# A change to a kernel

A Trainium2 kernel in Tile for eight cores. Each change is traced through the code before it is run; then its result is given, and at the end why.

## The inputs

From the reference program:

~~~python
D_MODEL = 1024
BATCH = 1
SEQ = 512
DEPTH = 2
GRID_W = 64
CTX_LEN = 256
ATTN_HEAD_DIM = 64
ATTN_HEADS = 8
ATTN_KV_HEADS = 2
ATTN_Q_PER_KV = ATTN_HEADS // ATTN_KV_HEADS
ATTN_WIDTH = ATTN_HEADS * ATTN_HEAD_DIM
ATTN_KV_WIDTH = ATTN_KV_HEADS * ATTN_HEAD_DIM
Q_BLOCK = 128
ROPE_THETA = 10000.0
ROPE_AXIS_DIM = ATTN_HEAD_DIM // 2
GLA_HEADS = 4
GLA_DK = 64
GLA_DV = 128
GLA_K_WIDTH = GLA_HEADS * GLA_DK
GLA_V_WIDTH = GLA_HEADS * GLA_DV
GLA_GATE_RANK = 16
GLA_GATE_TEMP = 16.0
GLA_CHUNK = 64
SGU_GROUPS = 4
SGU_CHUNK = 128
SGU_WIDTH = 512
SGU_GROUP_DIM = SGU_WIDTH // SGU_GROUPS
DEEPNORM_ALPHA = (2 * DEPTH) ** 0.25
DEEPNORM_BETA = (8 * DEPTH) ** -0.25
EPS = 1e-6
SPLIT_SIZES = (
    ATTN_WIDTH, ATTN_KV_WIDTH, ATTN_KV_WIDTH, ATTN_WIDTH,
    GLA_K_WIDTH, GLA_K_WIDTH, GLA_V_WIDTH, GLA_GATE_RANK, GLA_GATE_RANK,
    GLA_V_WIDTH,
    SGU_WIDTH, SGU_WIDTH, SGU_WIDTH,
    D_MODEL, D_MODEL, D_MODEL,
)
PROJ_WIDTH = sum(SPLIT_SIZES)
def setup_float32(seed: int = 0) -> dict:
    key = jax.random.key(0)
    ks = iter(jax.random.split(key, 32))
    def nrm(shape, s):
        return jax.random.normal(next(ks), shape, jnp.float32) * s
    L, D = DEPTH, D_MODEL
    return {
        "x": nrm((BATCH, SEQ, D), 1.0),
        "c": nrm((BATCH, D), 1.0),
        "ctx": nrm((BATCH, CTX_LEN, D), 1.0),
        "c_ctx": nrm((D,), 1.0),
        "w_ada": nrm((L, D, 3 * D), 0.5 * D ** -0.5),
        "b_ada": nrm((L, 3 * D), 0.02),
        "w_in": nrm((L, D, PROJ_WIDTH), D ** -0.5),
        "attn_q_norm": 1.0 + nrm((L, ATTN_HEAD_DIM), 0.02),
        "attn_k_norm": 1.0 + nrm((L, ATTN_HEAD_DIM), 0.02),
        "gla_a2_f": nrm((L, GLA_GATE_RANK, GLA_K_WIDTH), GLA_GATE_RANK ** -0.5),
        "gla_ab_f": nrm((L, GLA_K_WIDTH), 0.1),
        "gla_a2_b": nrm((L, GLA_GATE_RANK, GLA_K_WIDTH), GLA_GATE_RANK ** -0.5),
        "gla_ab_b": nrm((L, GLA_K_WIDTH), 0.1),
        "gla_o_norm": 1.0 + nrm((L, GLA_DV), 0.02),
        "sgu_ln_g": 1.0 + nrm((L, SGU_WIDTH), 0.02),
        "sgu_ln_b": nrm((L, SGU_WIDTH), 0.02),
        "sgu_w": nrm((L, SGU_GROUPS, SGU_CHUNK, SGU_CHUNK), SGU_CHUNK ** -0.5),
        "sgu_b": 1.0 + nrm((L, SGU_GROUPS, SGU_CHUNK), 0.02),
        "w_br_attn": nrm((L, ATTN_WIDTH, D), ATTN_WIDTH ** -0.5 * DEEPNORM_BETA),
        "w_br_gla": nrm((L, GLA_V_WIDTH, D), GLA_V_WIDTH ** -0.5 * DEEPNORM_BETA),
        "w_br_sgu": nrm((L, SGU_WIDTH, D), SGU_WIDTH ** -0.5 * DEEPNORM_BETA),
        "w_out": nrm((L, D, D), D ** -0.5 * DEEPNORM_BETA),
        "post_ln_g": 1.0 + nrm((L, D), 0.02),
        "post_ln_b": nrm((L, D), 0.02),
    }
def setup_float32(seed=0):
    import zlib
    import numpy as np
    out = dict(_drawn_inputs(seed))
    spreads = {}
    factors = {'ctx': 8.0,
     'c_ctx': 8.0,
     'b_ada': 8.0,
     'attn_q_norm': 8.0,
     'attn_k_norm': 8.0,
     'gla_a2_f': 8.0,
     'gla_ab_f': 8.0,
     'gla_a2_b': 8.0,
     'gla_ab_b': 8.0,
     'gla_o_norm': 64.0,
     'sgu_ln_g': 130.654,
     'sgu_ln_b': 119.783,
     'sgu_b': 125.952,
     'w_br_attn': 8.0}
    for name, (base, spread) in spreads.items():
        noise = np.random.default_rng([zlib.crc32(name.encode()), seed]).standard_normal(out[name].shape)
        drawn = base * np.exp(spread * noise) if base else spread * noise
        out[name] = __import__('jax').numpy.asarray(drawn.astype(out[name].dtype))
    for name, factor in factors.items():
        out[name] = (out[name] * factor).astype(out[name].dtype)
    return out
def setup_inputs():
    return {k: jnp.asarray(v).astype(jnp.bfloat16) for k, v in setup_float32(0).items()}
~~~

## The kernel

This version passes the check below. Parts that the changes do not touch are left out, as marked.

~~~python
import ml_dtypes
import numpy as np
import concourse.bass as bass
from concourse import mybir
AF = mybir.ActivationFunctionType
ALU = mybir.AluOpType
AX = mybir.AxisListType.X
BF = mybir.dt.bfloat16
F32 = mybir.dt.float32
GRP = [list(range(8))]
ALPHA = 4 ** 0.25
EPS = 1e-6
NLV = 7
def input_shard_spec():
    ax = ("core_a", "core_b", "hbm")
    return {"w_ada": (None, None, ax), "b_ada": (None, ax)}
def _gla_consts():
    P = 128
    M = np.zeros((9, P, P), np.float32)
    s = np.arange(P)[:, None]
    t = np.arange(P)[None, :]
    M[0] = s > t
# ... lines 23 to 63 left out
def _static_consts():
    P = 128
# ... lines 66 to 83 left out
def kernel(tc, ins, outs):
    nc = tc.nc
    V, S, T, PL, SY = nc.vector, nc.scalar, nc.tensor, nc.gpsimd, nc.sync
# ... lines 87 to 90 left out
    NB = dirb_np.shape[2]
# ... lines 92 to 97 left out
    with ExitStack() as es:
# ... lines 99 to 102 left out
        def PS():
            return pp.tile([128, 512], F32, name="ps", tag="ps")
        def PSB():
            return pp.tile([128, 1024], BF, name="psb", tag="ps")
# ... lines 107 to 111 left out
        cc = cp.tile([128, 2, 8], BF, name="cc")
# ... lines 113 to 115 left out
        def load_ada(l):
            wada.append(wp.tile([128, 8, 384], BF, name="wada%d" % l, tag="wada"))
            SY.dma_start(out=wada[l][:], in_=ins["w_ada"][l].rearrange("(p k) c -> p k c", k=8))
        load_ada(0)
        rows = cp.tile([33, 384], BF, name="brow")
        for l in range(2):
            S.dma_start(out=rows[32 * l:32 * l + 1, :], in_=ins["b_ada"][l:l + 1, :])
        csb = cp.tile([128, 544], BF, name="csb")
        S.dma_start(out=csb[:], in_=c_sb[:, :])
# ... lines 125 to 130 left out
        small = cp.tile([33, 512], BF, name="small")
        gap = [cp.tile([16, 2, 64], BF, name="gap%d" % l) for l in range(2)]
        sguw = [cp.tile([128, 128], BF, name="sguw%d" % l) for l in range(2)]
        gqk_bc = [cp.tile([128, 2, 64], BF, name="gqkb%d" % l) for l in range(2)]
        dirb = cp.tile([128, NB], BF, name="dirb")
        dirf = cp.tile([128, 20], F32, name="dirf")
        tab = cp.tile([128, 4, 2, 64], F32, name="tab")
        def load_win1(l):
# ... lines 139 to 142 left out
            d["z"] = wp.tile([128, 8, 64], BF, name="wz%d" % l, tag="wz")
            d["af"] = wp.tile([128, 8, 16], BF, name="waf%d" % l, tag="waf")
# ... lines 145 to 150 left out
        def load_win2(l, gate=None):
            d = wl[l]
            v = d["v"]
            w = d["w"] = wp.tile([128, 8, 640], BF, name="w%d" % l, tag="w")
            d["gqk"] = wp.tile([128, 8, 2, 64], BF, name="wgqk%d" % l, tag="wgqk")
            if gate is not None:
                PL.tensor_copy(w[0:1, 0, :], gate[0:1, 0:640])
                PL.tensor_copy(d["gqk"][0:1, 0].rearrange("p a b -> p (a b)"), gate[0:1, 0:128])
            for i in range(2):
                SY.dma_start(out=d["gqk"][:, :, i, :], in_=v[:, :, bass.ds(hd * 64 + 1280 + 256 * i, 64)])
            SY.dma_start(out=w[:, :, 320:384], in_=v[:, :, bass.ds(kvh * 64 + 512, 64)])
            SY.dma_start(out=w[:, :, 0:64], in_=v[:, :, bass.ds(pid * 64, 64)])
            if l == 0:
                SY.dma_start(out=dirb[:], in_=c_dirb[bass.ds(dr * 128, 128), :])
            SY.dma_start(out=w[:, :, 128:256], in_=v[:, :, bass.ds(hd * 128 + 1792, 128)])
            SY.dma_start(out=w[:, :, 256:320], in_=v[:, :, bass.ds(kvh * 64 + 640, 64)])
            SY.dma_start(out=w[:, :, 64:128], in_=v[:, :, bass.ds(pid * 64 + 768, 64)])
            for i in range(4):
                SY.dma_start(out=w[:, :, 384 + 64 * i:448 + 64 * i], in_=v[:, :, bass.ds(pid * 64 + 2336 + 512 * i, 64)])
        def load_gt(l, gate=None):
            d = wl[l]
            d["gt"] = wp.tile([128, 8, 384], BF, name="wgt%d" % l, tag="wgt")
            if gate is not None:
                PL.tensor_copy(d["gt"][0:1, 0, :], gate[0:1, 0:384])
            SY.dma_start(out=d["gt"][:], in_=d["v"][:, :, bass.ds(pid * 384 + 4384, 384)])
        def load_small(l):
            sm = small[32 * l:32 * l + 1, :]
            SY.dma_start(out=gqk_bc[l][:, 0, :], in_=ins["attn_q_norm"][l].partition_broadcast(128))
            SY.dma_start(out=gqk_bc[l][:, 1, :], in_=ins["attn_k_norm"][l].partition_broadcast(128))
            SY.dma_start(out=sguw[l][:], in_=ins["sgu_w"][l].rearrange("g t s -> (g t) s")[bass.ds(hd * 128, 128), :])
            SY.dma_start(out=sm[:, 128:256], in_=ins["gla_o_norm"][l:l + 1, :])
            SY.dma_start(out=sm[:, 256:320], in_=ins["sgu_ln_g"][l:l + 1, bass.ds(pid * 64, 64)])
            SY.dma_start(out=sm[:, 320:384], in_=ins["sgu_ln_b"][l:l + 1, bass.ds(pid * 64, 64)])
            SY.dma_start(out=sm[:, 384:512], in_=ins["sgu_b"][l].rearrange("g t -> (g t)").unsqueeze(0)[:, bass.ds(hd * 128, 128)])
        SY.dma_start(out=dirf[:], in_=c_dirf[bass.ds(dr * 128, 128), :])
        load_win1(0)
        xq = [ap.tile([128, 3, 1024], BF, name="xin%d" % t, tag="QE" if t == 0 else "KE") for t in range(2)]
# ... lines 188 to 201 left out
        xres = cp.tile([96, 1024], BF, name="xres", tag="xres")
        SY.dma_start(out=xres[0:64, :], in_=ins["x"][0][bass.ds(pid * 64, 64), :])
        SY.dma_start(out=xres[64:96, :], in_=ins["ctx"][0][bass.ds(pid * 32, 32), :])
        lnrow = cp.tile([16, 128], BF, name="lnrow")
# ... lines 206 to 211 left out
        def load_merge(l, gate=None):
            a = ins["w_br_attn"][l].rearrange("(r p) c -> p r c", p=64)
            s = ins["w_br_sgu"][l].rearrange("(r p) c -> p r c", p=64)
            g = ins["w_br_gla"][l].rearrange("(r p) c -> p r c", p=128)
            o = ins["w_out"][l].rearrange("(r p) c -> p r c", p=128)
            wAS[l] = wp.tile([128, 8, 1024], BF, name="wAS", tag="wAS")
            wG[l] = wp.tile([128, 4, 1024], BF, name="wG", tag="wG")
            wOl[l] = wp.tile([128, 8, 1024], BF, name="wO", tag="wO")
            if gate is not None:
                for w in (wAS[l], wG[l], wOl[l]):
                    PL.tensor_copy(w[0:1, :, 0:1], gate[0:1, 0:w.shape[1], 0:1])
                PL.tensor_copy(wAS[l][64:65, :, 0:1], gate[64:65, :, 0:1])
            for i in range(2):
                SY.dma_start(out=wG[l][:, 2 * i:2 * i + 2, :], in_=g[:, 2 * i:2 * i + 2, :])
            for i in range(2):
                SY.dma_start(out=wAS[l][0:64, 4 * i:4 * i + 4, :], in_=a[:, 4 * i:4 * i + 4, :])
                SY.dma_start(out=wAS[l][64:128, 4 * i:4 * i + 4, :], in_=s[:, 4 * i:4 * i + 4, :])
            for i in range(4):
                SY.dma_start(out=wOl[l][:, 2 * i:2 * i + 2, :], in_=o[:, 2 * i:2 * i + 2, :])
            lnbc.append([cp.tile([128, 512], BF, name="lnbc%d%d" % (l, j)) for j in range(2)])
            for j, nm in enumerate(("post_ln_g", "post_ln_b")):
                for h in range(2):
                    SY.dma_start(out=lnbc[l][j][64 * h:64 * h + 64, :], in_=ins[nm][l][512 * h:512 * h + 512].partition_broadcast(64))
        onesb = cp.tile([128, 128], BF, name="onesb")
        V.memset(onesb[:], 1.0)
        meanb = cp.tile([128, 128], BF, name="meanb")
        V.memset(meanb[:], 1.0 / 128.0)
        nhalf = cp.tile([128, 16], F32, name="nhalf")
        PL.memset(nhalf[:], -0.5)
        epsc = cp.tile([128, 1], F32, name="epsc")
        PL.memset(epsc[:], EPS)
        th = cp.tile([128, 16], F32, name="cth")
        ccf = cc[:].rearrange("p c k -> p (c k)")
        S.activation(th[:], ccf, AF.Tanh, scale=0.5)
        scs = cp.tile([128, 16], F32, name="scs")
        V.scalar_tensor_tensor(scs[:], th[:], 1.0, ccf, op0=ALU.add, op1=ALU.mult)
        sc = cp.tile([128, 2, 8], BF, name="sc")
        V.tensor_scalar(sc[:].rearrange("p c k -> p (c k)"), scs[:], 0.5, None, op0=ALU.mult)
        def a2a(c, dst, src, sem):
            c.remote_dma_broadcast_einops(dst, src, remote_sem=sem, rearrange="R p S f -> S p R f")
        def ada_stage(l):
            ps = PS()
            for j in range(3):
                o = ps[:, 2 * j:2 * j + 2]
                for k in range(8):
                    T.matmul(o, lhsT=wada[l][:, k, 128 * j:128 * j + 128], rhs=sc[:, :, k], start=(k == 0), stop=False)
                T.matmul(o, lhsT=rows[32 * l:32 * l + 1, 128 * j:128 * j + 128], rhs=onesb[32 * l:32 * l + 1, 0:2], start=False, stop=True)
            mine = cp.tile([128, 6], F32, name="adam%d" % l)
            V.tensor_copy(mine[:], ps[:, 0:6])
            al = cp.tile([128, 8, 6], F32, name="adaa%d" % l)
            return mine, al
        def gather(items):
            with tc.collective(replica_groups=GRP, shared_outs=[d_ for d_, _ in items], sems=len(items)) as c:
                for (d_, s_), sem in zip(items, c.sems):
                    c.remote_dma_broadcast_einops(d_, s_, remote_sem=sem, repeat="R p f -> S p R f")
                for (d_, s_), sem in zip(items, c.sems):
                    c.wait_inc(sem, 16, acquire=[d_])
        def ada_post(l, al):
            a = al[:].rearrange("p r (j c) -> p (r j) c", c=2)
            s1 = cp.tile([128, 8, 2], F32, name="s1_%d" % l)
            V.tensor_scalar(s1[:].rearrange("p k c -> p (k c)"), a[:, 8:16, :].rearrange("p k c -> p (k c)"), 1.0, None, op0=ALU.add)
            return dict(shift=a[:, 0:8, :], s1=s1, a=a)
        def run(g):
            for _ in g:
                pass
        def gate_rows(l, ad):
            gb = cp.tile([128, 8, 2], BF, name="gb_%d" % l)
# ... lines 279 to 283 left out
            gr = cp.tile([2, 1024], BF, name="gr_%d" % l, tag="row")
            V.tensor_copy(gr[:], pr[0:2, :])
            yield
            if l == 0:
                gt = cp.tile([96, 1024], BF, name="gate_0")
                for h in range(2):
                    pg = PS()
                    T.matmul(pg[0:96, :], lhsT=selT, rhs=gr[:, 512 * h:512 * h + 512], start=True, stop=True)
                    S.copy(gt[:, 512 * h:512 * h + 512], pg[0:96, :])
            else:
                gt = cp.tile([128, 512], BF, name="gate_1")
                pg = PS()
                for h in range(2):
                    T.matmul(pg[64 * h:64 * h + 64, :], lhsT=onesb[0:1, 0:64], rhs=gr[0:1, 512 * h:512 * h + 512], start=True, stop=True)
                S.copy(gt[:], pg[:])
            ad["gate"] = gt
        def prep_z(l):
            d = wl[l]
            a2 = cp.tile([16, 64], BF, name="a2_%d" % l)
            tmp = cp.tile([16, 64], F32, name="a2t_%d" % l)
            V.tensor_scalar(tmp[:], gap[l][:, 0, :], mF[0:16, :], None, op0=ALU.mult)
            V.scalar_tensor_tensor(a2[:], gap[l][:, 1, :], mB[0:16, :], tmp[:], op0=ALU.mult, op1=ALU.add)
            ab = cp.tile([1, 64], BF, name="ab_%d" % l)
            tb = cp.tile([1, 64], F32, name="abt_%d" % l)
            V.tensor_scalar(tb[:], small[32 * l:32 * l + 1, 0:64], mF[0:1, :], None, op0=ALU.mult)
            V.scalar_tensor_tensor(ab[:], small[32 * l:32 * l + 1, 64:128], mB[0:1, :], tb[:], op0=ALU.mult, op1=ALU.add)
            pt = PSB()
            for k in range(8):
                T.transpose(pt[0:16, 128 * k:128 * k + 128], d["af"][:, k, :], ident)
            yield
            at = cp.tile([16, 1024], BF, name="at_%d" % l, tag="row")
            V.tensor_copy(at[:], pt[0:16, :])
            yield
            pz = PS()
            for k in range(8):
                T.matmul(pz[:, 64 * k:64 * k + 64], lhsT=at[:, 128 * k:128 * k + 128], rhs=a2[:], start=True, stop=True)
            S.copy(d["z"][:].rearrange("p k c -> p (k c)"), pz[:])
            d["ab"] = ab
        def prep_small(l):
# ... lines 323 to 327 left out
            onc = cp.tile([128, 1], F32, name="onc%d" % l)
# ... lines 329 to 331 left out
            wsT = cp.tile([128, 128], BF, name="wsT%d" % l)
# ... lines 333 to 336 left out
            rs = cp.tile([33, 128], BF, name="rs%d" % l)[b1]
# ... lines 338 to 343 left out
            gB = cp.tile([128, 2, 64], F32, name="gB%d" % l)
            V.tensor_scalar(gB[:].rearrange("p a b -> p (a b)"), p2[:, 0:128], 0.5, None, op0=ALU.mult)
            d.update(onc=onc, gB=gB, wsT=wsT)
        def prep_rope(l):
# ... lines 348 to 350 left out
            At = cp.tile([128, 4, 2, 64], F32, name="At%d" % l, tag="At")
            Bs = cp.tile([128, 4, 2, 64], F32, name="Bs%d" % l, tag="Bs")
# ... lines 353 to 363 left out
        def hilo_w(l, ad):
# ... lines 365 to 367 left out
            for c in (1, 0):
                wf = ap.tile([128, 8, 128], F32, name="wf%d" % c, tag="wf%d" % c)
                hi = wp.tile([128, 8, 128], BF, name="whi%d" % c)
                lo = wp.tile([128, 8, 128], BF, name="wlo%d" % c)
# ... lines 372 to 377 left out
            s4 = ap.tile([128, 8, 4], BF, name="s4")
            def rows_():
                V.tensor_copy(s4[:, :, 0:2], ad["shift"])
                V.tensor_tensor(s4[:, :, 2:4], ad["shift"], s4[:, :, 0:2], op=ALU.subtract)
                pr = PS()
                for k in range(8):
                    T.matmul(pr[0:4, 0:128], lhsT=s4[:, k, :], rhs=wqk[:, k], start=(k == 0), stop=(k == 7))
                rh = ap.tile([4, 2, 128], BF, name="rh")
                V.tensor_copy(rh[:, 0, :], pr[0:4, 0:128])
                V.tensor_tensor(rh[:, 1, :], pr[0:4, 0:128], rh[:, 0, :], op=ALU.subtract)
                res["rh"] = rh
            return res, rows_
        def layer(l, hT, ad, xT=None, early=None, pre=None, pre2=None, mid=None, after=None, arrived=None):
# ... lines 391 to 393 left out
            qt0 = 2 if last else 0
            p0 = qt0 // 2
            nq = 6 - qt0
            nt = 64 if last else 96
            prs_q = range(p0, 3)
            def tokT(t, k):
                return hT[:, k, 128 * t:128 * t + 128]
            zab = ap.tile([128, 384], F32, name="zab")
            zmn = ap.tile([128, 384], F32, name="zmn", tag="Y1")
            ze = ap.tile([128, 384], F32, name="ze", tag="ym")
            g = ap.tile([128, 6, 64], BF, name="g")
            zps = []
            def st_z(ts):
                if not zps:
                    tc.keep_in_program_order(S.preload_act_table_set("natural_log_exp_and_others"))
                    zps.append(PS())
                ps = zps[0]
                for t in ts:
                    o = ps[:, 64 * t:64 * t + 64]
                    for k in range(8):
                        T.matmul(o, lhsT=tokT(t, k), rhs=d["z"][:, k, :], start=(k == 0), stop=False)
                    T.matmul(o, lhsT=onesb[0:1, 0:128], rhs=d["ab"][:], start=False, stop=True)
                if ts[-1] != 5:
                    return
                S.activation(zab[:], ps[:, 0:384], AF.Abs)
                S.activation(ze[:], zab[:], AF.Exp, scale=-1.0)
                V.tensor_scalar(zmn[:], ps[:, 0:384], 0.0, None, op0=ALU.min)
                S.activation(zab[:], ze[:], AF.Ln, bias=1.0)
                V.tensor_tensor(g[:].rearrange("p t c -> p (t c)"), zmn[:], zab[:], op=ALU.subtract)
            qT = ap.tile([128, 3, 128], BF, name="qT")
            kT = ap.tile([128, 3, 128], BF, name="kT")
            def st_gqk(*cs):
                for c in cs:
                    ps = PS()
                    a, b = (0, 256) if c else (256, 768)
                    for k in range(8):
                        T.matmul(ps[:, 0:b - a], lhsT=d["gqk"][:, k], rhs=hT[:, k, a:b], start=(k == 0), stop=(k == 7))
                    pv = ps[:, 0:b - a].rearrange("p (q a t) -> p q a t", a=2, t=128)
                    ds_ = slice(0, 1) if c else slice(1, 3)
                    for par in range(2):
                        V.tensor_copy(kT[64 * par:64 * par + 64, ds_, :], pv[64:128, :, par, :])
                        if not (last and c):
                            S.copy(qT[64 * par:64 * par + 64, ds_, :], pv[0:64, :, par, :])
            vt = ap.tile([128, 6, 192], BF, name="vt")
            tga = ap.tile([128, 2, 128], F32, name="tga")
            sag = ap.tile([128, 6, 64], BF, name="sag")
            def st_main(p):
                ps = PS()
                c0 = 128 if (last and p == 0) else 64
                pv = ps[:].rearrange("p (i c) -> p i c", i=2)
                for i in range(2):
                    for k in range(8):
                        T.matmul(pv[:, i, c0 - 64:256], lhsT=tokT(2 * p + i, k), rhs=w[:, k, c0:320], start=(k == 0), stop=(k == 7))
                S.copy(vt[:, 2 * p:2 * p + 2, :], pv[:, :, 64:256])
                if c0 == 64:
                    S.activation(tga[:, :, 0:64], pv[:, :, 0:64], AF.Tanh, scale=0.5)
                    V.scalar_tensor_tensor(sag[:, 2 * p:2 * p + 2, :], tga[:, :, 0:64], 1.0, pv[:, :, 0:64], op0=ALU.add, op1=ALU.mult)
            bns = ap.tile([128, 6, 6], F32, name="bns")
            svb = ap.tile([128, 6, 64], F32, name="svb")
            sub = ap.tile([128, 6, 64], BF, name="sub")
            ggt = ap.tile([128, 6, 64], BF, name="ggt")
            us = ap.tile([128, 6, 64], BF, name="us")
            tgg = ap.tile([128, 2, 64], F32, name="tgg")
            tgs = ap.tile([128, 2, 64], F32, name="tgs")
            sgt = ap.tile([128, 2, 64], F32, name="sgt")
            if last:
                V.memset(bns[:, 0:2, :], 0.0)
            def st_g2(p):
# ... lines 462 to 472 left out
                S.activation(tgs[:], pv[:, :, 192:256], AF.Tanh, scale=0.5)
                V.scalar_tensor_tensor(ggt[:, tt, :], tgg[:], 1.0, pv[:, :, 0:64], op0=ALU.add, op1=ALU.mult)
                V.scalar_tensor_tensor(sgt[:], tgs[:], 1.0, pv[:, :, 192:256], op0=ALU.add, op1=ALU.mult)
                PL.tensor_tensor(us[:, tt, :], sub[:, tt, :], sgt[:], op=ALU.mult)
            bna = ap.tile([128, 8, 36], F32, name="bna", tag="bna")
            YT = ap.tile([128, 6, 128], BF, name="YT")
            vn = ap.tile([128, 6, 64], BF, name="vn")
            def st_sgu():
                mv = ap.tile([128, 6, 2], F32, name="mv")
                for t in range(qt0, 6):
                    V.bn_aggr(mv[:, t, :], bna[:, :, 6 * t:6 * t + 6])
                rv_ = ap.tile([128, 6], F32, name="rvar")
                V.tensor_scalar(rv_[:, qt0:6], mv[:, qt0:6, 1], EPS, None, op0=ALU.add)
                PL.tensor_tensor(rv_[:, qt0:6], rv_[:, qt0:6], nhalf[:, 0:nq], op=ALU.pow)
                for t in range(qt0, 6):
                    PL.tensor_scalar(vn[:, t, :], svb[:, t, :], mv[:, t, 0:1], rv_[:, t:t + 1], op0=ALU.subtract, op1=ALU.mult)
                ug = ap.tile([128, 2, 6, 64], BF, name="ug", tag="tga2")
                for i in range(2):
                    PL.tensor_tensor(ug[:, i, qt0:6], us[:, qt0:6], d["gB"][:, i:i + 1, :].to_broadcast([128, nq, 64]), op=ALU.mult)
                yield
                ps = PS()
                o = ps[:, 64 * qt0:384]
                ov = o.rearrange("p (t c) -> p t c", c=64)
                T.matmul(o, lhsT=d["wsT"][:], rhs=vn[:, qt0:6, :], start=True, stop=True)
                ym = ap.tile([128, 6, 64], BF, name="ym", tag="ym")
                V.tensor_tensor(ym[:, qt0:6], ov, ug[:, 0, qt0:6], op=ALU.mult)
                V.tensor_tensor(YT[:, qt0:6, 64:128], ym[:, qt0:6], ug[:, 1, qt0:6], op=ALU.add)
            E = ap.tile([128, 3, 9, 128], BF, name="E")
            QE = ap.tile([128, 3, 8, 128], BF, name="QE", tag="QE")
            KE = ap.tile([128, 3, 8, 128], BF, name="KE", tag="KE")
            def st_E(p):
                only_end = last and p == 0
                for cb in range(1 if only_end else 3):
                    n = 128 if only_end else 384
                    ps = PS()
                    for par in range(2):
                        T.matmul(ps[64 * par:64 * par + 64, 0:n], lhsT=g[:, 2 * p + par, :], rhs=cM[:, 384 * cb:384 * cb + n], start=True, stop=True)
                    S.activation(E[:, p, 3 * cb:3 * cb + n // 128, :], ps[:, 0:n].rearrange("p (a t) -> p a t", t=128), AF.Exp)
                ne = 1 if only_end else 8
                V.tensor_tensor(KE[:, p, 0:ne, :], E[:, p, 0:ne, :], kT[:, p, :].unsqueeze(1).to_broadcast([128, ne, 128]), op=ALU.mult)
                if not only_end:
                    V.tensor_tensor(QE[:, p, :, :], E[:, p, 1:9, :], qT[:, p, :].unsqueeze(1).to_broadcast([128, 8, 128]), op=ALU.mult)
            LS = ap.tile([128, 18, 64], BF, name="LS")
            def st_A():
                psA = PS()
                for par in range(2):
                    for m in range(6):
                        T.matmul(psA[64 * par:64 * par + 64, 0:18], lhsT=g[:, m, :], rhs=cBt[:, m, par, :], start=(m == 0), stop=(m == 5))
                A = ap.tile([128, 18], F32, name="A")
                S.activation(A[:], psA[:, 0:18], AF.Exp)
                PL.tensor_tensor(A[:], A[:], avm, op=ALU.mult)
                PL.tensor_tensor(LS[:], i2s.unsqueeze(1).to_broadcast([128, 18, 64]), A[:].unsqueeze(2).to_broadcast([128, 18, 64]), op=ALU.mult)
            U = ap.tile([128, 3, 128], BF, name="U")
            def st_U():
                pk = PSB()
                for p in range(3):
                    T.transpose(pk[:, 128 * p:128 * p + 128], KE[:, p, 0, :], ident)
                kend = ap.tile([128, 3, 128], BF, name="kend")
                V.tensor_copy(kend[:].rearrange("p a b -> p (a b)"), pk[:, 0:384])
                yield
                pU = PS()
                for p in range(3):
                    for par in range(2):
                        T.matmul(pU[64 * par:64 * par + 64, 128 * p:128 * p + 128], lhsT=kend[:, p, 64 * par:64 * par + 64], rhs=vt[:, 2 * p + par, 0:128], start=True, stop=True)
                S.copy(U[:].rearrange("p a b -> p (a b)"), pU[:, 0:384])
            Sin = ap.tile([128, 3, 128], BF, name="Sin")
            def st_S():
                pS = PS()
                for ch in range(qt0, 6):
                    prs = [0] if ch < 2 else [0, 1, 2]
                    o = pS[64 * (ch % 2):64 * (ch % 2) + 64, 128 * (ch // 2):128 * (ch // 2) + 128]
                    for i, pr in enumerate(prs):
                        T.matmul(o, lhsT=LS[:, 3 * ch + pr, :], rhs=U[:, pr, :], start=(i == 0), stop=(i == len(prs) - 1))
                S.copy(Sin[:, p0:3, :], pS[:, 128 * p0:384].rearrange("p (a t) -> p a t", t=128))
            mk = ap.tile([128, 6, 288], BF, name="mk")
            red = ap.tile([128, 6, 32], BF, name="red")
# ... lines 549 to 552 left out
                def kk(lv, a, n):
                    return KE[b:b + 64, p, 1 + lv, a:a + n]
                def qq(lv, a, n):
                    return QE[b:b + 64, p, lv, a:a + n]
# ... lines 557 to 569 left out
            rt = ap.tile([128, 6, 2, 32], BF, name="rt")
            def st_red(p):
                cs = slice(2 * p, 2 * p + 2)
                m5 = mk[:, cs, 128:288].rearrange("p c (l i) -> p c l i", l=5)
                PL.tensor_tensor(rt[:, cs], m5[:, :, 0:2, :], m5[:, :, 2:4, :], op=ALU.add)
                PL.tensor_tensor(red[:, cs], rt[:, cs, 0, :], rt[:, cs, 1, :], op=ALU.add)
                PL.tensor_tensor(red[:, cs], red[:, cs], m5[:, :, 4, :], op=ALU.add)
                for j in range(4):
                    a = 32 * j
                    V.tensor_tensor(mk[a:a + 32, cs, a:a + 32], mk[a:a + 32, cs, a:a + 32], red[a:a + 32, cs, :], op=ALU.add)
            Y2 = ap.tile([128, 8, nt], BF, name="Y2", tag="Y2")
            Y2v = Y2[:].rearrange("p (q a i) t -> p q a i t", q=2, a=2)
            def st_glao(par):
                ps = PS()
                b = 64 * par
                for p in prs_q:
                    ch = 2 * p + par
                    o = ps[:, 128 * p:128 * p + 128]
                    T.matmul(o, lhsT=Sin[b:b + 64, p, :], rhs=QE[b:b + 64, p, 7, :], start=True, stop=False)
                    T.matmul(o, lhsT=vt[:, ch, 0:128], rhs=mk[:, ch, 0:128], start=False, stop=True)
                if not last:
                    S.copy(Y2[:, 4 * par:4 * par + 4, 64:96], ps[:, 0:128].rearrange("p (s t) -> p s t", s=4))
                S.copy(Y2v[:, :, par, :, 0:64], ps[:, 128:384].rearrange("p (q i t) -> p q i t", q=2, i=2))
            kH = ap.tile([128, 768], BF, name="kH")
            kL = ap.tile([64, 768], BF, name="kL")
            qA = ap.tile([128, 768], BF, name="qA")
            if not last:
                hl, hl_rows = early
            def st_qk(p):
# ... lines 599 to 619 left out
                ss = ap.tile([128, 2, 2], F32, name="ss", tag="ss%d" % p)
                jk = ap.tile([128, 64], F32, name="jk")
# ... lines 622 to 626 left out
                rst = ap.tile([128, 2, 2], F32, name="rst", tag="rst%d" % p)
                PL.tensor_tensor(rst[:, :, w0:2], sv, nhalf[:, 0:2 * nw].rearrange("p (a b) -> p a b", a=2), op=ALU.pow)
                r = ap.tile([128, 2, 2, 64], F32, name="r", tag="r%d" % (p % 2))
                if p == 0:
                    V.tensor_tensor(r[:, :, w0:2], pv[:, :, w0:2], gqk_bc[l][:, w0:2, :].unsqueeze(1).to_broadcast([128, 2, nw, 64]), op=ALU.mult)
                else:
                    t2 = ap.tile([128, 2, 2, 64], F32, name="t2", tag="t2%d" % (p % 2))
# ... lines 634 to 643 left out
                HL = ap.tile([128, 2, 2, 2, 64], BF, name="HL", tag="HL%d" % (p % 2))
# ... lines 645 to 665 left out
            sm_ = ap.tile([128, 6, 2], F32, name="sm")
            nm = ap.tile([128, 6], F32, name="nm")
            mx = ap.tile([128, 6, 2], F32, name="mx")
# ... lines 669 to 671 left out
            def st_sc(t):
                qs = slice(128 * t, 128 * t + 128)
                segs = [(0, 256)] if t < 2 else [(0, 512), (512, 768)]
                P = Pall[:, t % 2, :]
# ... lines 676 to 686 left out
                for i, (a, b) in enumerate(segs):
                    S.activation(P[:, a:b], pss[i][:, 0:b - a], AF.Exp, bias=nm[:, t:t + 1], accum_out=sm_[:, t, i:i + 1])
                return P
            def st_pT(t, P):
                n = 2 if t < 2 else 6
                pt = PSB()
                for j in range(n):
                    T.transpose(pt[:, 128 * j:128 * j + 128], P[:, 128 * j:128 * j + 128], ident)
                PT = Pall[:, 2 + t % 2, :]
                V.tensor_copy(PT[:, 0:128 * n], pt[:, 0:128 * n])
                rr = ap.tile([128, 1], F32, name="rr", tag="rr%d" % t)
                V.tensor_scalar(rr[:], sm_[:, t, 0:1], sm_[:, t, 1:2], 2.0, op0=ALU.add, op1=ALU.mult)
                V.reciprocal(rr[:], rr[:])
                return t, PT, rr, n
            def st_pv(t, PT, rr, n):
                po = PS()
                for j in range(n):
                    T.matmul(po[:, 0:64], lhsT=PT[:, 128 * j:128 * j + 128], rhs=vt[:, j, 128:192], start=(j == 0), stop=(j == n - 1))
                V.scalar_tensor_tensor(YT[:, t, 0:64], po[:, 0:64], rr[:], sag[:, t, :], op0=ALU.mult, op1=ALU.mult)
            GG = ap.tile([64, 8, nt], BF, name="GG", tag="GG")
            GT = ap.tile([128, 8, 3, nt], BF, name="GT", tag="GT")
            def st_gate(j, c):
                n = 256 if c else 512
                tk = slice(64, 96) if c else slice(0, 64)
                pg = PS()
                a = 0 if c else 256
                for k in range(8):
                    T.matmul(pg[:, 0:n], lhsT=d["gt"][:, k, 128 * j:128 * j + 128], rhs=hT[:, k, a:a + n], start=(k == 0), stop=(k == 7))
                tg = ap.tile([128, 512], BF, name="tgt", tag="tgt%d" % (j % 2))
                S.activation(tg[:, 0:n], pg[:, 0:n], AF.Tanh, scale=0.5)
                V.tensor_scalar(GT[:, :, j, tk], tg[:, 0:n].rearrange("p (s t) -> p s t", s=8), 0.5, 0.5, op0=ALU.mult, op1=ALU.add)
            def st_ggT():
                pt = PSB()
                for t in range(qt0, 6):
                    T.transpose(pt[0:64, 128 * t:128 * t + 128], ggt[:, t, :], ident)
                S.copy(GG[:, :, 0:64], pt[0:64, 256:768].rearrange("p (s t) -> p s t", s=8))
                if not last:
                    S.copy(GG[:, :, 64:96], pt[0:64, 0:256].rearrange("p (s t) -> p s t", s=8))
            def st_Y1():
                pt = PSB()
                for t in range(qt0, 6):
                    T.transpose(pt[:, 128 * t:128 * t + 128], YT[:, t, :], ident)
                V.tensor_copy(Y1[:, :, 0:64], pt[:, 256:768].rearrange("p (s t) -> p s t", s=8))
                if not last:
                    S.copy(Y1[:, :, 64:96], pt[:, 0:256].rearrange("p (s t) -> p s t", s=8))
            gates = [(j, c) for j in range(3) for c in ((0,) if last else (0, 1))]
            def fill(n=1):
                for _ in range(n):
                    if gates:
                        st_gate(*gates.pop(0))
            GR = ap.tile([128, 8, 3, nt], BF, name="GR", tag="GR")
            GGR = ap.tile([64, 8, nt], BF, name="GGR", tag="GGR")
            YR1 = ap.tile([128, 8, nt], BF, name="YR1", tag="YR1")
            YR2 = ap.tile([128, 8, nt], BF, name="YR2", tag="YR2")
# ... lines 741 to 796 left out
            Pall = ap.tile([128, 4, 768], BF, name="Pall", tag="E")
# ... lines 798 to 803 left out
            for t in range(qt0, 6):
                P = st_sc(t)
# ... lines 806 to 825 left out
            gg = ap.tile([128, 4, nt], BF, name="gg", tag="qT")
# ... lines 827 to 830 left out
            og = ap.tile([128, 4, nt], BF, name="og", tag="kT")
            V.tensor_tensor(og[:], y2v[:, 0], y2v[:, 1], op=ALU.add)
            osq = ap.tile([128, 4, nt], BF, name="osq", tag="kend")
# ... lines 834 to 837 left out
            orr = ap.tile([128, 384], F32, name="orr", tag="zab")
# ... lines 839 to 842 left out
            Y1 = ap.tile([128, 8, nt], BF, name="Y1", tag="Y1")
            st_Y1()
            a2a(c, YR1[:], Y1[:], sems[3])
            yg = ap.tile([128, 4, nt], BF, name="yg", tag="U")
            V.tensor_tensor(yg[:], og[:], orr[:, 0:4 * nt].rearrange("p (h t) -> p h t", h=4), op=ALU.mult)
            macc = ap.tile([128, 8, nt], F32, name="macc", tag="wf0")
            mb = ap.tile([128, 8, nt], BF, name="mb", tag="kH")
            mt = ap.tile([128, 8, nt], F32, name="mt", tag="wf1")
            mt2 = ap.tile([128, 8, nt], F32, name="mt2", tag="mk")
            c.wait_inc(sems[2], 16, acquire=[GR[:]])
            pv = lambda x: x[:, 0:4 * nt].rearrange("p (j t) -> p j t", j=4)
            for hf in range(2):
                fs = slice(4 * hf, 4 * hf + 4)
                pc = PS()
                for i in range(4):
                    cs = slice(128 * (4 * hf + i), 128 * (4 * hf + i) + 128)
                    for h in range(4):
                        T.matmul(pc[:, nt * i:nt * i + nt], lhsT=wG[l][:, h, cs], rhs=yg[:, h, :], start=(h == 0), stop=(h == 3))
                V.tensor_tensor(mt2[:, fs, :], pv(pc), GRv[:, 8 + 4 * hf:12 + 4 * hf, :], op=ALU.mult)
            c.wait_inc(sems[3], 16, acquire=[YR1[:]])
            ccm.__exit__(None, None, None)
            nxt = after(YR1) if after is not None else None
            pv2 = lambda x: x[:, 0:2 * nt].rearrange("p (j t) -> p j t", j=2)
            for qd in range(4):
                fs = slice(2 * qd, 2 * qd + 2)
                pa, pb = PS(), PS()
                for i in range(2):
                    cs = slice(128 * (2 * qd + i), 128 * (2 * qd + i) + 128)
                    for rr in range(8):
                        T.matmul(pa[:, nt * i:nt * i + nt], lhsT=wAS[l][0:64, rr, cs], rhs=YR1[0:64, rr, :], start=(rr == 0), stop=(rr == 7))
                        T.matmul(pb[:, nt * i:nt * i + nt], lhsT=wAS[l][64:128, rr, cs], rhs=YR1[64:128, rr, :], start=(rr == 0), stop=(rr == 7))
                V.tensor_tensor(macc[:, fs, :], pv2(pa), GRv[:, 2 * qd:2 * qd + 2, :], op=ALU.mult)
                V.tensor_tensor(mt[:, fs, :], pv2(pb), GRv[:, 16 + 2 * qd:18 + 2 * qd, :], op=ALU.mult)
                V.tensor_tensor(macc[:, fs, :], macc[:, fs, :], mt2[:, fs, :], op=ALU.add)
                V.tensor_tensor(mb[:, fs, :], macc[:, fs, :], mt[:, fs, :], op=ALU.add)
            if last:
                rr_ = ap.tile([128, 512], F32, name="resid1", tag="QE")
                bs2 = ap.tile([128, 2, 2], F32, name="bs3")
                jk2 = ap.tile([128, 256], F32, name="jk2", tag="tgt0")
                tt = ap.tile([128, 512], F32, name="tt1", tag="wf0")
                for q in range(2):
                    qs = slice(256 * q, 256 * q + 256)
                    po = PS()
                    for j in range(8):
# ... lines 887 to 889 left out
                    V.scalar_tensor_tensor(rr_[:, qs], ad["xres"][:, qs], ALPHA, tt[:, qs], op0=ALU.mult, op1=ALU.add)
                    S.activation(jk2[:], rr_[:, qs], AF.Copy, accum_out=bs2[:, q, 0:1])
                    S.activation(jk2[:], rr_[:, qs], AF.Square, accum_out=bs2[:, q, 1:2])
                m2 = ap.tile([128, 1], F32, name="m2")
# ... lines 894 to 896 left out
                ms = ap.tile([128, 2], F32, name="ms")
                V.tensor_copy(ms[:], pst[:, 0:2])
                V.tensor_tensor(m2[:], ms[:, 0:1], ms[:, 0:1], op=ALU.mult)
                rs2 = ap.tile([128, 1], F32, name="rs3")
                V.tensor_scalar(rs2[:], ms[:, 1:2], m2[:], EPS, op0=ALU.subtract, op1=ALU.add)
                PL.tensor_tensor(rs2[:], rs2[:], nhalf[:, 0:1], op=ALU.pow)
                return rr_, ms, rs2
            rr_ = ap.tile([96, 1024], F32, name="resid", tag="QE")
            bs2 = ap.tile([96, 4, 6], F32, name="bs2")
            for q in range(4):
                po = PS()
                hs = slice(256 * q, 256 * q + 256)
                for j in range(8):
                    T.matmul(po[0:nt, 0:256], lhsT=mb[:, j, :], rhs=wOl[l][:, j, hs], start=(j == 0), stop=(j == 7))
                tt = ap.tile([96, 256], F32, name="tt%d" % (q % 2), tag="wf%d" % (q % 2))
                V.tensor_tensor(tt[:], po[0:nt, 0:256], ad["gate"][:, hs], op=ALU.mult)
                V.scalar_tensor_tensor(rr_[:, hs], ad["xres"][:, hs], ALPHA, tt[:], op0=ALU.mult, op1=ALU.add)
                V.bn_stats(bs2[:, q, :], rr_[:, hs])
            mv2 = ap.tile([96, 2], F32, name="mv2")
            V.bn_aggr(mv2[:], bs2[:])
            rs2 = ap.tile([96, 1], F32, name="rs2")
            V.tensor_scalar(rs2[:], mv2[:, 1:2], EPS, None, op0=ALU.add)
            PL.tensor_tensor(rs2[:], rs2[:], nhalf[0:96, 0:1], op=ALU.pow)
            xh = ap.tile([96, 1024], BF, name="xh", tag="KE")
            nb_ = ap.tile([96, 1], F32, name="nb_")
            nm_ = ap.tile([96, 1], F32, name="nm_")
            V.tensor_scalar(nm_[:], mv2[:, 0:1], -1.0, None, op0=ALU.mult)
            PL.tensor_tensor(nb_[:], nm_[:], rs2[:], op=ALU.mult)
            V.tensor_scalar(xh[:, 0:512], rr_[:, 0:512], mv2[:, 0:1], rs2[:], op0=ALU.subtract, op1=ALU.mult)
            S.activation(xh[:, 512:1024], rr_[:, 512:1024], AF.Identity, bias=nb_[:], scale=rs2[:])
# ... lines 927 to 931 left out
        xT = wp.tile([128, 8, 768], BF, name="xT", tag="wO")
        hT = ap.tile([128, 8, 768], BF, name="hT0", tag="hT")
# ... lines 934 to 959 left out
        pairm = cp.tile([128, 128], F32, name="pairm")
        for h in range(2):
            PL.tensor_scalar(pairm[:, 64 * h:64 * h + 64], i2s, 8.0 / 1024.0, None, op0=ALU.mult)
        af = cp.tile([128, 8, 2], F32, name="aff")
        bf_ = cp.tile([128, 8, 2], F32, name="bff")
        adl = []
        def pre():
            mine1, al1 = ada_stage(1)
            adl.append(al1)
            return [(al1[:], mine1[:])]
        def pre2():
            run(gate_rows(0, ad0))
        def mid():
# ... lines 973 to 983 left out
            lnc = cp.tile([128, 2, 8], F32, name="lnc")
            V.tensor_copy(lnc[:].rearrange("p a b -> p (a b)"), pc[:, 0:16])
            V.tensor_tensor(af[:], ad1["s1"][:], lnc[:, 0, :].unsqueeze(2).to_broadcast([128, 8, 2]), op=ALU.mult)
            V.tensor_tensor(bf_[:], ad1["s1"][:], lnc[:, 1, :].unsqueeze(2).to_broadcast([128, 8, 2]), op=ALU.mult)
            V.tensor_tensor(bf_[:], bf_[:], ad1["shift"], op=ALU.add)
        def before_next(yr):
            load_gt(1, yr[:].rearrange("p a b -> p (a b)"))
            prep_rope(1)
            hT1 = ap.tile([128, 8, 768], BF, name="hT1", tag="hT")
            dc, dl = hT1[:, :, 0:256], hT1[:, :, 256:768]
            cm = tc.collective(replica_groups=GRP, shared_outs=[dc, dl], sems=2)
            return hT1, dc, dl, cm, cm.__enter__()
        xh0, (hT1, dc, dl, cm, c) = layer(0, hT, ad0, xT, hl0, pre, pre2, mid, before_next, lambda g: load_win2(1, g[:].rearrange("p a b -> p (a b)")))
        ad1 = adl[1]
        hown = ap.tile([128, 8, 96], BF, name="hown", tag="qA")
        for h in range(2):
            pt = PSB()
            for k in range(4 * h, 4 * h + 4):
                T.transpose(pt[:, 96 * k:96 * k + 96], xh0[:, 128 * k:128 * k + 128], ident[0:96, 0:96])
            for k in range(4 * h, 4 * h + 4):
                V.tensor_scalar(hown[:, k, 64:96], pt[:, 96 * k + 64:96 * k + 96], af[:, k, 1:2], bf_[:, k, 1:2], op0=ALU.mult, op1=ALU.add)
            for k in range(4 * h, 4 * h + 4):
                if k % 2:
                    S.activation(hown[:, k, 0:64], pt[:, 96 * k:96 * k + 64], AF.Identity, bias=bf_[:, k, 0:1], scale=af[:, k, 0:1])
                else:
                    V.tensor_scalar(hown[:, k, 0:64], pt[:, 96 * k:96 * k + 64], af[:, k, 0:1], bf_[:, k, 0:1], op0=ALU.mult, op1=ALU.add)
        r0, r1 = c.sems
        c.remote_dma_broadcast_einops(dc, hown[:, :, 64:96], remote_sem=r0, repeat="R p k t -> S p k (R t)")
        c.remote_dma_broadcast_einops(dl, hown[:, :, 0:64], remote_sem=r1, repeat="R p k t -> S p k (R t)")
        c.wait_inc(r0, 16, acquire=[dc])
        c.wait_inc(r1, 16, acquire=[dl])
        cm.__exit__(None, None, None)
        xr1 = cp.tile([128, 512], BF, name="xr1", tag="xres")
        xt1 = ap.tile([128, 512], F32, name="xt1", tag="E")
        xs1 = ap.tile([128, 512], BF, name="xs1", tag="wf1")
        for h in range(2):
            S.copy(xs1[64 * h:64 * h + 64, :], xh0[0:64, 512 * h:512 * h + 512])
        PL.tensor_tensor(xt1[:], xs1[:], lnbc[0][0][:], op=ALU.mult)
        PL.tensor_tensor(xr1[:], xt1[:], lnbc[0][1][:], op=ALU.add)
        load_merge(1, gate=hT1)
        ad1["xres"] = xr1
        rr1, ms1, rs1 = layer(1, hT1, ad1)
        fo = ap.tile([128, 512], BF, name="fo", tag="KE")
        ft = ap.tile([128, 512], F32, name="ft", tag="E")
        fin = ap.tile([128, 8, 512], BF, name="fin", tag="hT")
# ... lines 1029 to 1043 left out
~~~

## The check

Each version is built for the chip and then run in the instruction-level simulator with its race detector on. The run must end, and the outputs must be finite and agree with the reference within bounds. A version can fail by a data race, a semaphore race, a deadlock, NaN or inf, wrong values, a read of memory that it has not written, or a refusal by the build. The simulator fills memory that was never written with NaN and refuses most reads of bytes that still belong to an earlier tile. Tile gives a tile its slot at its first write; tiles of one tag take their slots in the order in which the code first writes them, while other ready work may be reordered; a deadlock over slots is found when the kernel is built.

## Change 1, to the kernel above

~~~diff
--- before.py
+++ after.py
@@ -289,13 +289,13 @@
                 for h in range(2):
                     pg = PS()
                     T.matmul(pg[0:96, :], lhsT=selT, rhs=gr[:, 512 * h:512 * h + 512], start=True, stop=True)
-                    S.copy(gt[:, 512 * h:512 * h + 512], pg[0:96, :])
+                    S.activation(gt[:, 512 * h:512 * h + 512], pg[0:96, :], AF.Copy, scale=0.5)
             else:
                 gt = cp.tile([128, 512], BF, name="gate_1")
                 pg = PS()
                 for h in range(2):
                     T.matmul(pg[64 * h:64 * h + 64, :], lhsT=onesb[0:1, 0:64], rhs=gr[0:1, 512 * h:512 * h + 512], start=True, stop=True)
-                S.copy(gt[:], pg[:])
+                S.activation(gt[:], pg[:], AF.Copy, scale=0.5)
             ad["gate"] = gt
         def prep_z(l):
             d = wl[l]
@@ -404,8 +404,9 @@
             g = ap.tile([128, 6, 64], BF, name="g")
             zps = []
             def st_z(ts):
+                if not zps and not last:
+                    tc.keep_in_program_order(S.preload_act_table_set("natural_log_exp_and_others"))
                 if not zps:
-                    tc.keep_in_program_order(S.preload_act_table_set("natural_log_exp_and_others"))
                     zps.append(PS())
                 ps = zps[0]
                 for t in ts:
@@ -483,7 +484,7 @@
                     V.bn_aggr(mv[:, t, :], bna[:, :, 6 * t:6 * t + 6])
                 rv_ = ap.tile([128, 6], F32, name="rvar")
                 V.tensor_scalar(rv_[:, qt0:6], mv[:, qt0:6, 1], EPS, None, op0=ALU.add)
-                PL.tensor_tensor(rv_[:, qt0:6], rv_[:, qt0:6], nhalf[:, 0:nq], op=ALU.pow)
+                tc.keep_in_program_order(PL.tensor_tensor(rv_[:, qt0:6], rv_[:, qt0:6], nhalf[:, 0:nq], op=ALU.pow))
                 for t in range(qt0, 6):
                     PL.tensor_scalar(vn[:, t, :], svb[:, t, :], mv[:, t, 0:1], rv_[:, t:t + 1], op0=ALU.subtract, op1=ALU.mult)
                 ug = ap.tile([128, 2, 6, 64], BF, name="ug", tag="tga2")
@@ -693,7 +694,10 @@
                 for j in range(n):
                     T.transpose(pt[:, 128 * j:128 * j + 128], P[:, 128 * j:128 * j + 128], ident)
                 PT = Pall[:, 2 + t % 2, :]
-                V.tensor_copy(PT[:, 0:128 * n], pt[:, 0:128 * n])
+                if last and t % 2:
+                    S.copy(PT[:, 0:128 * n], pt[:, 0:128 * n])
+                else:
+                    V.tensor_copy(PT[:, 0:128 * n], pt[:, 0:128 * n])
                 rr = ap.tile([128, 1], F32, name="rr", tag="rr%d" % t)
                 V.tensor_scalar(rr[:], sm_[:, t, 0:1], sm_[:, t, 1:2], 2.0, op0=ALU.add, op1=ALU.mult)
                 V.reciprocal(rr[:], rr[:])
@@ -712,9 +716,7 @@
                 a = 0 if c else 256
                 for k in range(8):
                     T.matmul(pg[:, 0:n], lhsT=d["gt"][:, k, 128 * j:128 * j + 128], rhs=hT[:, k, a:a + n], start=(k == 0), stop=(k == 7))
-                tg = ap.tile([128, 512], BF, name="tgt", tag="tgt%d" % (j % 2))
-                S.activation(tg[:, 0:n], pg[:, 0:n], AF.Tanh, scale=0.5)
-                V.tensor_scalar(GT[:, :, j, tk], tg[:, 0:n].rearrange("p (s t) -> p s t", s=8), 0.5, 0.5, op0=ALU.mult, op1=ALU.add)
+                S.activation(GT[:, :, j, tk], pg[:, 0:n].rearrange("p (s t) -> p s t", s=8), AF.Tanh, scale=0.5)
             def st_ggT():
                 pt = PSB()
                 for t in range(qt0, 6):
@@ -858,7 +860,7 @@
                     cs = slice(128 * (4 * hf + i), 128 * (4 * hf + i) + 128)
                     for h in range(4):
                         T.matmul(pc[:, nt * i:nt * i + nt], lhsT=wG[l][:, h, cs], rhs=yg[:, h, :], start=(h == 0), stop=(h == 3))
-                V.tensor_tensor(mt2[:, fs, :], pv(pc), GRv[:, 8 + 4 * hf:12 + 4 * hf, :], op=ALU.mult)
+                V.scalar_tensor_tensor(mt2[:, fs, :], GRv[:, 8 + 4 * hf:12 + 4 * hf, :], 1.0, pv(pc), op0=ALU.add, op1=ALU.mult)
             c.wait_inc(sems[3], 16, acquire=[YR1[:]])
             ccm.__exit__(None, None, None)
             nxt = after(YR1) if after is not None else None
@@ -871,8 +873,8 @@
                     for rr in range(8):
                         T.matmul(pa[:, nt * i:nt * i + nt], lhsT=wAS[l][0:64, rr, cs], rhs=YR1[0:64, rr, :], start=(rr == 0), stop=(rr == 7))
                         T.matmul(pb[:, nt * i:nt * i + nt], lhsT=wAS[l][64:128, rr, cs], rhs=YR1[64:128, rr, :], start=(rr == 0), stop=(rr == 7))
-                V.tensor_tensor(macc[:, fs, :], pv2(pa), GRv[:, 2 * qd:2 * qd + 2, :], op=ALU.mult)
-                V.tensor_tensor(mt[:, fs, :], pv2(pb), GRv[:, 16 + 2 * qd:18 + 2 * qd, :], op=ALU.mult)
+                V.scalar_tensor_tensor(macc[:, fs, :], GRv[:, 2 * qd:2 * qd + 2, :], 1.0, pv2(pa), op0=ALU.add, op1=ALU.mult)
+                V.scalar_tensor_tensor(mt[:, fs, :], GRv[:, 16 + 2 * qd:18 + 2 * qd, :], 1.0, pv2(pb), op0=ALU.add, op1=ALU.mult)
                 V.tensor_tensor(macc[:, fs, :], macc[:, fs, :], mt2[:, fs, :], op=ALU.add)
                 V.tensor_tensor(mb[:, fs, :], macc[:, fs, :], mt[:, fs, :], op=ALU.add)
             if last:
@@ -910,7 +912,7 @@
                     T.matmul(po[0:nt, 0:256], lhsT=mb[:, j, :], rhs=wOl[l][:, j, hs], start=(j == 0), stop=(j == 7))
                 tt = ap.tile([96, 256], F32, name="tt%d" % (q % 2), tag="wf%d" % (q % 2))
                 V.tensor_tensor(tt[:], po[0:nt, 0:256], ad["gate"][:, hs], op=ALU.mult)
-                V.scalar_tensor_tensor(rr_[:, hs], ad["xres"][:, hs], ALPHA, tt[:], op0=ALU.mult, op1=ALU.add)
+                (PL if q < 2 else V).scalar_tensor_tensor(rr_[:, hs], ad["xres"][:, hs], ALPHA, tt[:], op0=ALU.mult, op1=ALU.add)
                 V.bn_stats(bs2[:, q, :], rr_[:, hs])
             mv2 = ap.tile([96, 2], F32, name="mv2")
             V.bn_aggr(mv2[:], bs2[:])
@@ -996,17 +998,21 @@
         xh0, (hT1, dc, dl, cm, c) = layer(0, hT, ad0, xT, hl0, pre, pre2, mid, before_next, lambda g: load_win2(1, g[:].rearrange("p a b -> p (a b)")))
         ad1 = adl[1]
         hown = ap.tile([128, 8, 96], BF, name="hown", tag="qA")
+        hf_ = ap.tile([128, 4, 64], F32, name="hf_", tag="r0")
         for h in range(2):
             pt = PSB()
             for k in range(4 * h, 4 * h + 4):
                 T.transpose(pt[:, 96 * k:96 * k + 96], xh0[:, 128 * k:128 * k + 128], ident[0:96, 0:96])
-            for k in range(4 * h, 4 * h + 4):
-                V.tensor_scalar(hown[:, k, 64:96], pt[:, 96 * k + 64:96 * k + 96], af[:, k, 1:2], bf_[:, k, 1:2], op0=ALU.mult, op1=ALU.add)
-            for k in range(4 * h, 4 * h + 4):
-                if k % 2:
-                    S.activation(hown[:, k, 0:64], pt[:, 96 * k:96 * k + 64], AF.Identity, bias=bf_[:, k, 0:1], scale=af[:, k, 0:1])
-                else:
-                    V.tensor_scalar(hown[:, k, 0:64], pt[:, 96 * k:96 * k + 64], af[:, k, 0:1], bf_[:, k, 0:1], op0=ALU.mult, op1=ALU.add)
+            ks = slice(4 * h, 4 * h + 4)
+            ptv = pt[:, 0:768].rearrange("p (k t) -> p k t", k=8)
+            for w0, w1, cx in ((64, 96, 1), (0, 64, 0)):
+                if h == 0 and cx == 0:
+                    for k in range(4):
+                        S.activation(hown[:, k, 0:64], ptv[:, k, 0:64], AF.Identity, bias=bf_[:, k, 0:1], scale=af[:, k, 0:1])
+                    continue
+                n = w1 - w0
+                V.tensor_tensor(hf_[:, :, 0:n], ptv[:, ks, w0:w1], af[:, ks, cx:cx + 1].to_broadcast([128, 4, n]), op=ALU.mult)
+                V.tensor_tensor(hown[:, ks, w0:w1], hf_[:, :, 0:n], bf_[:, ks, cx:cx + 1].to_broadcast([128, 4, n]), op=ALU.add)
         r0, r1 = c.sems
         c.remote_dma_broadcast_einops(dc, hown[:, :, 64:96], remote_sem=r0, repeat="R p k t -> S p k (R t)")
         c.remote_dma_broadcast_einops(dl, hown[:, :, 0:64], remote_sem=r1, repeat="R p k t -> S p k (R t)")
@@ -1017,7 +1023,7 @@
         xt1 = ap.tile([128, 512], F32, name="xt1", tag="E")
         xs1 = ap.tile([128, 512], BF, name="xs1", tag="wf1")
         for h in range(2):
-            S.copy(xs1[64 * h:64 * h + 64, :], xh0[0:64, 512 * h:512 * h + 512])
+            tc.keep_in_program_order(S.copy(xs1[64 * h:64 * h + 64, :], xh0[0:64, 512 * h:512 * h + 512]))
         PL.tensor_tensor(xt1[:], xs1[:], lnbc[0][0][:], op=ALU.mult)
         PL.tensor_tensor(xr1[:], xt1[:], lnbc[0][1][:], op=ALU.add)
         load_merge(1, gate=hT1)
~~~

### Trace

1. The hunks in order.
 - (a) `gate_rows`: the copies from PSUM into `gate_0` [96,1024] and `gate_1` [128,512] become `AF.Copy, scale=0.5`.
 - (b) `st_z`: the table preload is issued only when not `last`; `zps.append(PS())` stays.
 - (c) `st_sgu`: the `pow` on `rv_` is kept in program order.
 - (d) `st_pT`: for odd `t` of the last layer, ScalarE copies `pt` to `PT`.
 - (e) `st_gate`: `tg` (tags tgt0, tgt1) goes, and the tanh goes straight into `GT`.
 - (f) The merge: three multiplies become `(GRv + 1.0) * psum`.
 - (g) The layer-0 residual: for `q < 2` the `scalar_tensor_tensor` moves to GpSimd.
 - (h) `hown`: a new tile `hf_` on tag `r0`, wider VectorE ops, and four ScalarE ops in the first half.
 - (i) The copies into `xs1` are kept in program order.

2. Arithmetic of (a), (e) and (f) together. The old gate was 0.5·tanh(x/2)+0.5. `GT` now holds t = tanh(x/2), and the merge forms (t+1)·p, which is twice the old product.
 - All three branches double: `mt2` for `GRv` 8..15, `macc` for 0..7, `mt` for 16..23. So `macc + mt2 + mt` is exactly double, and so is `mb`.
 - The product with `wOl` doubles, and layer 0's `tt = po * ad["gate"]` meets a halved gate, so `tt` is unchanged.
 - Does layer 1 apply the gate too? The lines that form its `tt` (887 to 889) are left out. `gate_1` has the [128,512] shape of `tt`, and the printed code ends `gate_rows` with `ad["gate"] = gt` for both layers. The other printed `gate` arguments are data copies into weight tiles that DMAs overwrite.
 - Scaling by 0.5 and doubling cost no bf16 precision. The old code rounded tanh to bf16 in `tg` and then rounded the sigmoid; now there is one rounding. The scales balance.

3. Shapes in (e). For c = 0, n = 512 and `s=8` gives [128,8,64] against `tk = 0:64`. For c = 1, n = 256 gives [128,8,32] against 64:96, which exists only when nt = 96. The last layer's `gates` contain only c = 0, so `GT` [128,8,3,64] fits.
 - The loop over j = 0, 1, 2 covers every element, so the exchange sends no unwritten byte.
 - The input is fp32 PSUM on ScalarE and the output is SBUF with a stride in the free dimension; the partition dimension is dim 0.
 - `jk2` still uses tag `tgt0` with 256·4 = 1024 bytes. It is now the only printed tile there, so nothing has to release before it.

4. Operands in (f). `GRv[:, 8:12, :]` is [128,4,nt] bf16 in SBUF and `pv(pc)` is [128,4,nt] in PSUM, with an fp32 output of the same shape. For the quarters, `pv2` gives [128,2,nt]: at qd = 0 `GRv` 0:2 and 16:18, at qd = 3 6:8 and 22:24. The Trainium skill's PSUM page allows a VectorE instruction one tensor input from PSUM, and there is exactly one. Swapping the operand order changes nothing else; `wait_inc(sems[2], ..., acquire=[GR[:]])` still stands before the first read.

5. Hunk (a) for banks. `pg[0:96, :]` is read after its matmul stopped, with the same tile and extents as before. In layer 1 both 64-partition halves are written before the single read. An immediate scale on Copy adds no operand.

6. Hunk (b). Does layer 1 lose a table it needs? The Trainium skill's ScalarE page says that a missing function yields garbage, but that a back-end pass puts a load before every activation that needs one. The removed call is a preload, not a producer of data, and nothing waits on a result of it. `zps` is still filled on the first trip, so `zps[0]` exists; on later trips both conditions are false. This costs at most extra loads.

7. Hunks (c) and (i): can holding order close a cycle?
 - `pow` reads `rv_`, written by the VectorE line just above it, which reads `mv`, from `bna`. All of these precede it in the code.
 - The `xs1` copies read `xh0`, complete when `layer(0, ...)` returned, and write tag `wf1`, whose former tile `tt1` has its last reader at q = 3. That is earlier again.
 - An edge that follows code order added to dependencies that also follow code order makes no loop. For the copies, `c.wait_inc(r1...)` precedes them, and sends that follow are not needed by anything earlier. No deadlock follows from the printed lines.

8. Hunk (d). In the last layer t runs 2 to 5: t = 3 and 5 go to ScalarE, 2 and 4 to VectorE. n = 6, so 768 columns of `pt` are read, all written by six transposes. `PT` is `Pall[:, 3, :]` for odd t, as before. ScalarE may read bf16 PSUM at element alignment and writes SBUF. Does `P` for the next t collide? It uses slots 0 and 1 of `Pall`, and Tile tracks the engine change for `st_pv`.

9. Hunk (g): is everything legal for GpSimd? `rr_` (fp32), `ad["xres"]` (bf16) and `tt` (fp32) are all SBUF; PSUM is read only by the VectorE multiply into `tt`. Shapes are [96,256] on each side for `hs` 0:256 and 256:512.
 - The Trainium skill does not say whether this two-operator form runs on GpSimd; the printed passing code uses that engine only for `tensor_tensor`, `tensor_scalar`, copies and memsets. This stays open as a build risk.
 - Slots: at q = 2 the new `tt0` on `wf0` waits for GpSimd's read at q = 0; at q = 3 `tt1` waits for q = 1. `bn_stats` waits on the GpSimd write through Tile's semaphore. The GpSimd work ahead in the code (`load_gt`'s gate copy) reads the already arrived `YR1`, so it drains.

10. Hunk (h), slots. `hf_` is 4·64·4 = 1024 bytes, and `r` is 2·2·64·4 = 1024, so tag `r0` does not grow. Layer 0 writes `r` at p = 0 and p = 2 on this tag, all long before; layer 1's first `r` is written after `hf_`'s last read in the code. The order of first writes matches.

11. Hunk (h), trips.
 - h = 0: transposes fill columns 0 to 383 of `pt`. `ptv` is [128,8,96]; with (64,96,1), `ks` = 0:4 and n = 32, `hf_[:, :, 0:32]` is written and then read into `hown[:, 0:4, 64:96]`. With cx = 0, four ScalarE ops write `hown[:, 0:4, 0:64]`.
 - h = 1: a new `pt`, columns 384 to 767, and `ks` = 4:8 reads exactly those. Both windows go through `hf_`, with n = 32 and then 64; each read covers only the n just written.
 - All 8·96 elements of `hown` are therefore written before the two broadcasts. `af[:, ks, cx:cx+1]` is [128,4,1] broadcast to [128,4,n], the same affine as before with an fp32 intermediate.
 - ScalarE and VectorE both read the h = 0 bank; Tile serialises two engines on one bank. Each VectorE multiply has one PSUM input.
 - Do the new kernel-level names disturb a closure? `ks`, `n`, `w0`, `w1`, `cx` are set before `layer(1, ...)`; the printed helpers assign their own `n`. `st_qk` uses `w0`, and the line that sets it is left out.

12. Weighing. No certain fault was found. The scale change closes in both layers as far as printed, and `hf_` fits its tag with every read preceded by its write. The riskiest new access is the GpSimd `scalar_tensor_tensor` writing `rr_`; its memory operands are closed by `tt` being SBUF, while the instruction form rests on the builder. The forecast is a pass, with a build refusal as the main alternative.

Verdict before the run: it passes the check (chance of passing: 80 in 100).

### Result

The version was refused by the build.

~~~text
ValueError: I-1867: Engine Pool is invalid for TensorScalarPtr instruction. Must be DVE. A scalar_tensor_tensor runs only on the Vector engine (DVE), and the compiler refuses the program. Use nc.vector.scalar_tensor_tensor
~~~

## Trying a fix

Step 9 of the trace left this open as a build risk. I-1867 refuses a TensorScalarPtr instruction on engine Pool: it is the layer-0 residual `(PL if q < 2 else V).scalar_tensor_tensor(rr_[:, hs], ...)`, which picks `PL` for q = 0 and 1. The repair tried here issues this form on VectorE for every q.

~~~diff
--- before.py
+++ after.py
@@ -913,5 +913,5 @@
                 tt = ap.tile([96, 256], F32, name="tt%d" % (q % 2), tag="wf%d" % (q % 2))
                 V.tensor_tensor(tt[:], po[0:nt, 0:256], ad["gate"][:, hs], op=ALU.mult)
-                (PL if q < 2 else V).scalar_tensor_tensor(rr_[:, hs], ad["xres"][:, hs], ALPHA, tt[:], op0=ALU.mult, op1=ALU.add)
+                V.scalar_tensor_tensor(rr_[:, hs], ad["xres"][:, hs], ALPHA, tt[:], op0=ALU.mult, op1=ALU.add)
                 V.bn_stats(bs2[:, q, :], rr_[:, hs])
             mv2 = ap.tile([96, 2], F32, name="mv2")
~~~

Every printed `scalar_tensor_tensor` is then on VectorE, and the restored residual line is the one of the passing kernel, with the same operands and slots, so the refusal should go. No tile or count is added. What remains is the rest of the change, which the build may not have reached: the doubled gates against the halved gate rows, with layer 1's product in left-out lines, `hf_` on tag `r0`, and the orders kept in program order. These trace as sound, so a pass is likely. Chance of passing: 85 in 100.

The patched version passed the check.

The run confirms that the refused line was the only thing that stopped the build and the check; the patched version was not run on a chip. The patch cures the fault but gives up hunk (g): q = 0 and 1 return to VectorE. Keeping that work on Pool would need a scaling and an addition as separate instructions. The other hunks passed together; none was tested alone.

## Why change 1 failed

The deciding rule comes from the message: a `scalar_tensor_tensor` "runs only on the Vector engine (DVE)". It concerns the instruction form, so SBUF operands with matching [96,256] shapes do not help. In the passing kernel the same statement reads `V.scalar_tensor_tensor(...)` for all four q, which protected it.

On a chip. The build refuses this version, so no program exists and nothing reaches a chip.

The trace in hindsight. Step 9 settled memory, shapes and slots but left the form itself as "This stays open as a build risk"; step 12 then ranked a refusal below a pass. The printed kernel pointed the other way. Step 9 itself noted that `PL` issues only `tensor_tensor`, `tensor_scalar`, `tensor_copy` and `memset` there; it did not add that each printed `scalar_tensor_tensor` is on `V`, even with only SBUF operands, as in `V.scalar_tensor_tensor(scs[:], th[:], 1.0, ccf, op0=ALU.add, op1=ALU.mult)`. That is a hint and not proof; knowing the builder's engine rule settles it.

Step 9 names `load_gt`'s copy as Pool work ahead, but in layer 0 `after` runs `prep_rope(1)` too, whose lines are partly left out. The trace named no second definite fault, and the patched version passed with all the other hunks in place.

To carry over. When a change moves an instruction from VectorE to GpSimd, check that this instruction form is allowed on GpSimd as well as its operands: `scalar_tensor_tensor` is refused there, while the `tensor_scalar` and `tensor_tensor` instructions that the printed kernel issues on `PL` are accepted.
